# Mixer block: the short-convolution C projection moved to a seven-product block multiply, and the LRU decay rebuilt from Exp plus one Newton step

A Trainium2 kernel in Tile, reviewed for correctness before it was run.

## The reference

~~~python
import math
import jax, jax.numpy as jnp
from jax import lax
import numpy as np
D_MODEL = 2048
BATCH = 1
SEQ = 256
DEPTH = 1
D_MIX = D_MODEL
D_LRU = D_MIX // 2
D_SC = D_MIX - D_LRU
N_LRU_HEADS = 8
LRU_HEAD_DIM = D_LRU // N_LRU_HEADS
N_SC_HEADS = 8
LRU_CONV_WIDTH = 4
SC_CONV_WIDTH = 3
LRU_C = 8.0
D_FF = 5632
FFN_RESIDUAL_SCALE = 0.5
NORM_EPS = 1e-6
D_IN_PROJ = 2 * D_LRU + 3 * D_SC
kernel_name = "hawk_shortconv_macaron_hybrid"
def rms_norm(x, gain):
    xf = x.astype(jnp.float32)
    var = jnp.mean(xf * xf, axis=-1, keepdims=True)
    return (xf * lax.rsqrt(var + NORM_EPS) * gain.astype(jnp.float32)).astype(x.dtype)
def swiglu_ffn(x, w_gate, w_up, w_down):
    return (jax.nn.silu(x @ w_gate) * (x @ w_up)) @ w_down
def causal_depthwise_conv(x, w):
    K = w.shape[0]
    S = x.shape[1]
    xp = jnp.pad(x, ((0, 0), (K - 1, 0), (0, 0)))
    y = xp[:, 0:S] * w[0]
    for k in range(1, K):
        y = y + xp[:, k:k + S] * w[k]
    return y
def _lru_combine(left, right):
    a_l, b_l = left
    a_r, b_r = right
    return a_l * a_r, a_r * b_l + b_r
def rg_lru(x, w_a, b_a, w_i, b_i, lam):
    Bsz, S, W = x.shape
    xh = x.reshape(Bsz, S, N_LRU_HEADS, LRU_HEAD_DIM)
    r = jax.nn.sigmoid(jnp.einsum('bshi,hij->bshj', xh, w_a) + b_a).reshape(Bsz, S, W)
    i = jax.nn.sigmoid(jnp.einsum('bshi,hij->bshj', xh, w_i) + b_i).reshape(Bsz, S, W)
    log_a = -LRU_C * r.astype(jnp.float32) * jax.nn.softplus(-lam.astype(jnp.float32))
    a = jnp.exp(log_a)
    mult = jnp.sqrt(-jnp.expm1(2.0 * log_a))
    u = mult * (i * x).astype(jnp.float32)
    _, h = lax.associative_scan(_lru_combine, (a, u), axis=1)
    return h.astype(x.dtype)
def setup_inputs(seed: int = 0) -> dict:
    key = jax.random.key(seed)
    ks = jax.random.split(key, 32)
    f32 = jnp.float32
    def normal(k, shape, fan_in):
        return jax.random.normal(k, shape, f32) * (fan_in ** -0.5)
    def gain(k, shape):
        return 1.0 + 0.02 * jax.random.normal(k, shape, f32)
    def small(k, shape):
        return 0.01 * jax.random.normal(k, shape, f32)
    L = DEPTH
    a0 = jax.random.uniform(ks[13], (L, D_LRU), f32, 0.9, 0.999) ** (1.0 / LRU_C)
    lru_lambda = jnp.log(a0) - jnp.log1p(-a0)
    return {
        "x": jax.random.normal(ks[0], (BATCH, SEQ, D_MODEL), f32),
        "ffn1_norm": gain(ks[1], (L, D_MODEL)),
        "ffn1_w_gate": normal(ks[2], (L, D_MODEL, D_FF), D_MODEL),
        "ffn1_w_up": normal(ks[3], (L, D_MODEL, D_FF), D_MODEL),
        "ffn1_w_down": normal(ks[4], (L, D_FF, D_MODEL), D_FF),
        "mix_norm": gain(ks[5], (L, D_MODEL)),
        "w_in": normal(ks[6], (L, D_MODEL, D_IN_PROJ), D_MODEL),
        "lru_conv_w": normal(ks[7], (L, LRU_CONV_WIDTH, D_LRU), LRU_CONV_WIDTH),
        "lru_conv_b": small(ks[8], (L, D_LRU)),
        "lru_w_a": normal(ks[9], (L, N_LRU_HEADS, LRU_HEAD_DIM, LRU_HEAD_DIM), LRU_HEAD_DIM),
        "lru_b_a": small(ks[10], (L, N_LRU_HEADS, LRU_HEAD_DIM)),
        "lru_w_i": normal(ks[11], (L, N_LRU_HEADS, LRU_HEAD_DIM, LRU_HEAD_DIM), LRU_HEAD_DIM),
        "lru_b_i": small(ks[12], (L, N_LRU_HEADS, LRU_HEAD_DIM)),
        "lru_lambda": lru_lambda,
        "sc_conv_w": normal(ks[14], (L, SC_CONV_WIDTH, D_SC), SC_CONV_WIDTH),
        "lru_out_norm": gain(ks[15], (L, D_LRU)),
        "sc_out_norm": gain(ks[16], (L, D_SC)),
        "w_out": normal(ks[17], (L, D_MIX, D_MODEL), D_MIX),
        "ffn2_norm": gain(ks[18], (L, D_MODEL)),
        "ffn2_w_gate": normal(ks[19], (L, D_MODEL, D_FF), D_MODEL),
        "ffn2_w_up": normal(ks[20], (L, D_MODEL, D_FF), D_MODEL),
        "ffn2_w_down": normal(ks[21], (L, D_FF, D_MODEL), D_FF),
        "final_norm": gain(ks[22], (D_MODEL,)),
    }
def reference(x, ffn1_norm, ffn1_w_gate, ffn1_w_up, ffn1_w_down, mix_norm, w_in,
              lru_conv_w, lru_conv_b, lru_w_a, lru_b_a, lru_w_i, lru_b_i, lru_lambda,
              sc_conv_w, lru_out_norm, sc_out_norm, w_out,
              ffn2_norm, ffn2_w_gate, ffn2_w_up, ffn2_w_down, final_norm):
    for l in range(DEPTH):
        x = x + FFN_RESIDUAL_SCALE * swiglu_ffn(rms_norm(x, ffn1_norm[l]),
                                                ffn1_w_gate[l], ffn1_w_up[l], ffn1_w_down[l])
        z = rms_norm(x, mix_norm[l]) @ w_in[l]
        o = 0
        lru_x = z[..., o:o + D_LRU]; o += D_LRU
        lru_gate = z[..., o:o + D_LRU]; o += D_LRU
        sc_b = z[..., o:o + D_SC]; o += D_SC
        sc_c = z[..., o:o + D_SC]; o += D_SC
        sc_x = z[..., o:o + D_SC]
        xc = causal_depthwise_conv(lru_x, lru_conv_w[l]) + lru_conv_b[l]
        h = rg_lru(xc, lru_w_a[l], lru_b_a[l], lru_w_i[l], lru_b_i[l], lru_lambda[l])
        y_lru = h * jax.nn.gelu(lru_gate, approximate=True)
        y_sc = sc_b * causal_depthwise_conv(sc_c * sc_x, sc_conv_w[l])
        y = jnp.concatenate([rms_norm(y_lru, lru_out_norm[l]),
                             rms_norm(y_sc, sc_out_norm[l])], axis=-1)
        x = x + y @ w_out[l]
        x = x + FFN_RESIDUAL_SCALE * swiglu_ffn(rms_norm(x, ffn2_norm[l]),
                                                ffn2_w_gate[l], ffn2_w_up[l], ffn2_w_down[l])
    return rms_norm(x, final_norm)
_drawn_inputs = setup_inputs
def setup_inputs(seed=0):
    import zlib
    import numpy as np
    out = dict(_drawn_inputs(seed))
    spreads = {}
    factors = {'ffn1_norm': 4.861,
     'lru_b_a': 49.762,
     'lru_b_i': 30.866,
     'lru_out_norm': 109.378,
     'sc_out_norm': 110.947,
     'ffn2_norm': 27.404,
     'final_norm': 22.639}
    for name, (base, spread) in spreads.items():
        noise = np.random.default_rng([zlib.crc32(name.encode()), seed]).standard_normal(out[name].shape)
        drawn = base * np.exp(spread * noise) if base else spread * noise
        out[name] = __import__('jax').numpy.asarray(drawn.astype(out[name].dtype))
    for name, factor in factors.items():
        out[name] = (out[name] * factor).astype(out[name].dtype)
    return out
~~~

## The kernel before

This version passed the check below.

Parts that the change does not touch are left out, as marked.

~~~python
import math
from collections import deque
from contextlib import ExitStack
import concourse.bass as bass
import concourse.tile as tile
from concourse import mybir
from concourse._compat import with_exitstack
from concourse.masks import make_identity
F32 = mybir.dt.float32
F32R = mybir.dt.float32r
AF = mybir.ActivationFunctionType
ALU = mybir.AluOpType
AX = mybir.AxisListType
P = 128
D = 2048
S = 256
FF = 5632
NT = S // P
KD = D // P
KF = FF // P
CW = 512
NC_D = D // CW
UK = 4
NH = 8
EPS = 1e-6
SQRT_FLOOR = 2.0**-114
# ... lines 27 to 36 left out
def hybrid_block(ctx: ExitStack, tc: tile.TileContext, a: dict, out: bass.AP):
# ... lines 38 to 44 left out
    owed = [0.0]
    def defer(cost, fn):
        pending.append((cost, fn))
    def flush():
        while pending:
            pending.popleft()[1]()
    def pump(budget):
        owed[0] = min(owed[0], 0.0) + budget
        while pending and owed[0] > 0:
# ... lines 54 to 56 left out
    const = ctx.enter_context(tc.tile_pool(name="const", bufs=1, side="left"))
    splits = ctx.enter_context(tc.tile_pool(name="splits", bufs=2, side="left"))
    bigs = ctx.enter_context(tc.tile_pool(name="bigs", bufs=10, side="left"))
    stream = ctx.enter_context(tc.tile_pool(name="stream", bufs=1, side="right"))
    raws = ctx.enter_context(tc.tile_pool(name="raws", bufs=3, side="right"))
    work = ctx.enter_context(tc.tile_pool(name="work", bufs=2, side="right"))
    psum = ctx.enter_context(tc.tile_pool(name="psum", bufs=8, space=bass.MemoryType.PSUM))
    def bank(name):
        return psum.tile([P, 512], F32, tag="ps", name=name)
    def f32(ap):
        return ap.bitcast(F32)
    xres = stream.tile([P, NT, D], F32, name="xres")
# ... lines 69 to 71 left out
    ident = const.tile([P, P], F32, name="ident")
    make_identity(nc, ident)
    ones = const.tile([P, P], F32, name="ones")
    dve.memset(ones, 1.0)
    early = const.tile([P, 1], F32, name="early")
# ... lines 77 to 84 left out
    def load_vectors(group, name, engine, after=None):
        n = sum(g[2] for g in group)
        rows = const.tile([n, P], F32, name=f"rows_{name}")
        cols = const.tile([P, n], F32, name=f"cols_{name}")
# ... lines 89 to 91 left out
        for key, ap, k in group:
            engine.dma_start(rows[at : at + k, :], ap.rearrange("(r p) -> r p", p=P))
            vec[key] = cols[:, at : at + k]
            at += k
        def turn():
            pv = bank(f"pv_{name}")
            pe.transpose(pv[:, :n], rows, ident[:n, :n])
# ... lines 99 to 105 left out
    def load_more(after):
        turns.extend(
            [
                load_vectors(
# ... lines 110 to 119 left out
                    "many",
                    nc.gpsimd,
                    after,
                ),
                load_vectors(
# ... lines 125 to 128 left out
                    "conv",
                    nc.gpsimd,
                    after,
                ),
            ]
        )
    def big(name):
        return bigs.tile([P, UK, 2 * S], F32R, tag="big", name=name)
    extra = []
    turn_of = {"split": 0}
    def load(src, name, pieces=((0, UK),), loaded=None, kept=False):
        if kept:
            raw = extra[0].tile([P, UK, CW], F32, tag="kept", name=f"raw_{name}", bufs=2)
        else:
            raw = raws.tile([P, UK, CW], F32, tag="raw", name=f"raw_{name}")
        for i, e in pieces:
            sp.dma_start(raw[:, i:e, :], src[i * P : e * P].rearrange("(j p) c -> p j c", p=P))
            if loaded:
                loaded(i)
        return raw
    def split_tiles(name):
        pool, bufs = splits, 2
        if extra:
            turn_of["split"] += 1
            if turn_of["split"] % 3 == 0:
                pool, bufs = extra[0], 1
        return [pool.tile([P, UK, CW], F32R, tag=part, name=f"{part}_{name}", bufs=bufs) for part in ("hi", "lo")]
    def low_part(raw, hi, lo):
        dve.tensor_tensor(lo, raw, f32(hi), op=ALU.subtract)
    def blocks(hi, lo):
        return [(hi[:, j, :], lo[:, j, :]) for j in range(UK)]
    def parts_of(raw, name):
        hi, lo = split_tiles(name)
        for h in (slice(0, 2), slice(2, UK)):
            act.copy(hi[:, h, :], raw[:, h, :])
        low_part(raw, hi, lo)
        return blocks(hi, lo)
    def unit(src, name):
        return parts_of(load(src, name), name)
    def stationary(tile, t):
        return [(tile[:, j, t * P : (t + 1) * P], tile[:, j, S + t * P : S + (t + 1) * P]) for j in range(UK)]
    def multiply(targets, blk, apart=False, middle=None, late=None, pieces=(range(UK),), within=None):
        more = dict(skip_group_check=True) if apart else {}
        for js in pieces:
            for i, (ps, st, begin, _) in enumerate(targets):
                if within and js is pieces[-1] and i == len(targets) - 1:
                    within()
                for j in js:
                    pe.matmul(ps, st[j][0], blk[j][0], start=begin and j == 0, stop=False, **more)
                    pe.matmul(ps, st[j][1], blk[j][0], start=False, stop=False, **more)
        if middle:
            middle()
        for i, (ps, st, _, end) in enumerate(targets):
            if late and i == len(targets) - 1:
                late()
            for j in range(UK):
                pe.matmul(ps, st[j][0], blk[j][1], start=False, stop=end and j == UK - 1, **more)
    class Norm:
        def __init__(self, name, gain):
            self.name, self.gain = name, gain
            self.xT = [None] * (KD // UK)
            self.ss = work.tile([P, NT, NC_D], F32, tag="ss", name=f"ss_{name}")
        def squares(self, c, ts=range(NT)):
            for t in ts:
                junk = work.tile([P, CW], F32, tag="junk", name=f"junk_{self.name}_{c}_{t}", bufs=1)
                act.activation(
                    junk, xres[:, t, c * CW : (c + 1) * CW], AF.Square, accum_out=self.ss[:, t, c : c + 1]
                )
        def transposed(self, k, src, whole):
            pt = bank(f"pt_{self.name}_{k}")[:, :S]
            for t in range(NT):
                pe.transpose(pt[:, t * P : (t + 1) * P], src[t], ident)
            g = self.gain[:, k : k + 1]
            hi, lo = whole[:, k % UK, :S], whole[:, k % UK, S:]
            return [
                lambda: act.activation(hi, pt, AF.Copy, scale=g),
                lambda: dve.scalar_tensor_tensor(lo, pt, g, f32(hi), op0=ALU.mult, op1=ALU.subtract),
            ]
        def turn(self, ks):
            for k in ks:
                if k % UK == 0:
                    self.xT[k // UK] = big(f"xT_{self.name}_{k // UK}")
                for part in self.transposed(k, [xres[:, t, k * P : (k + 1) * P] for t in range(NT)], self.xT[k // UK]):
                    part()
        def turn_in_steps(self, c, src, whole):
            made = [self.transposed(UK * c + j, [z[:, j * P : (j + 1) * P] for z in src], whole) for j in range(UK)]
            return [lambda i=i: [m[i]() for m in made] for i in range(2)]
        def later(self, c, turn=True):
            if turn:
                defer(1.6, lambda: self.turn(range(4 * c, 4 * c + 4)))
            defer(0.1, lambda: self.squares(c))
        def factor(self):
            tot = work.tile([P, NT], F32, tag="tot", name=f"tot_{self.name}")
            dve.reduce_sum(tot, self.ss, axis=AX.X)
            self.r = inv_sqrt(tot, D, self.name)
        def diagonals(self):
            self.diag = [work.tile([P, P], F32, tag="diag", name=f"diag_{self.name}_{t}") for t in range(NT)]
            for t in range(NT):
                dve.tensor_scalar(self.diag[t], ident, self.r[:, t : t + 1], None, op0=ALU.mult)
        def rows(self):
            pb = bank(f"pb_{self.name}")
            for t in range(NT):
                pe.matmul(pb[:, t * P : (t + 1) * P], ones, self.diag[t], start=True, stop=True)
            self.bc = work.tile([P, S], F32, tag="bc", name=f"bc_{self.name}")
            dve.tensor_copy(self.bc, pb[:, :S])
    def inv_sqrt(tot, n, name, w=NT):
        def t(tag):
            return work.tile([P, w], F32, tag=f"{tag}{w}", name=f"{tag}_{name}")
        v, s, y, q, r = (t(tag) for tag in "vsyqr")
        dve.tensor_scalar(v, tot, 1.0 / n, EPS, op0=ALU.mult, op1=ALU.add)
        act.activation(s, v, AF.Sqrt)
        dve.reciprocal(y, s)
        dve.tensor_tensor(q, y, y, op=ALU.mult)
        dve.scalar_tensor_tensor(q, q, -0.5, v, op0=ALU.mult, op1=ALU.mult)
        dve.scalar_tensor_tensor(r, q, 1.5, y, op0=ALU.add, op1=ALU.mult)
        return r
    def columns(w, c0, xT, name):
        ps = [bank(f"ps_{name}_{f}") for f in range(4)]
        for u in range(KD // UK):
            blk = unit(w[u * UK * P : (u + 1) * UK * P, c0 : c0 + CW], f"{name}_{u}")
            for part in range(2):
                for j in range(UK):
                    x = xT[u][:, j, :]
                    for f in range(4):
                        wf = blk[j][part][:, f * P : (f + 1) * P]
                        if part == 0:
                            pe.matmul(ps[f], wf, x, start=u == 0 and j == 0, stop=False)
                        else:
                            end = u == KD // UK - 1 and j == UK - 1
                            pe.matmul(ps[f][:, :S], wf, x[:, :S], start=False, stop=end)
            pump(1.5)
        return ps
    def product(w, c, us, y, name, stagger=False, between=None):
        ps = [bank(f"ps_{name}_{t}") for t in range(NT)]
        cs = slice(c * CW, (c + 1) * CW)
        late = []
        for i, u in enumerate(us):
            blk = unit(w[u * UK * P : (u + 1) * UK * P, cs], f"{name}_{u}")
            begin, end = i == 0, i == len(us) - 1
            if stagger and i >= len(us) - 2:
                late.append((u, blk, begin, end))
            else:
                multiply([(ps[t], stationary(y(u), t), begin, end) for t in range(NT)], blk)
            if between:
                between(i)
            pump(1.5)
        for t in range(NT):
            for i, (u, blk, begin, end) in enumerate(late):
                if t < NT - 1:
                    multiply([(ps[t], stationary(y(u), t), begin, end)], blk)
                elif not end:
                    multiply([(ps[t], stationary(y(u), t), begin, i == len(late) - 2)], blk)
                else:
# ... lines 282 to 284 left out
        return ps
    def seven_of(sf, x0, x1, v, spare, parts, meanwhile=None):
        a11, a12, a21, a22 = v[0, 0], v[0, 1], v[1, 0], v[1, 1]
        parts = dict(zip((4, 5, 6, 2), parts))
        quads = {4: spare, 5: a11, 6: a21, 2: a12}
        sf.update({0: stationary(x0, 0), 1: stationary(x1, 0), 3: stationary(x1, 1)})
        def high(i):
            hi, lo = parts[i]
            act.copy(hi, quads[i])
            sf[i] = [(hi[:, j, :], lo[:, j, :]) for j in range(UK)]
        def low(i):
            hi, lo = parts[i]
            dve.tensor_tensor(lo, quads[i], f32(hi), op=ALU.subtract)
        def two():
            dve.tensor_tensor(a21, a11, a21, op=ALU.subtract)
            dve.tensor_tensor(a11, spare, a11, op=ALU.subtract)
        def last():
            dve.tensor_tensor(a12, a12, a11, op=ALU.subtract)
        dve.tensor_tensor(spare, a21, a22, op=ALU.add)
        high(4)
        if meanwhile:
            meanwhile()
        low(4)
        return two, last, high, low
    def quad(tile):
        return tile.rearrange("p (j c) -> p j c", j=UK)
    def seven(w, rows, cols, sf, xs, name, keep, done, between=None, early=False, own=None):
        apart = {}
        if own:
            a, c = (bank(f"ps_{name}_{n}") for n in "ac")
            apart.update({(t, 1): bank(f"ps_{name}_x{t}1") for t in range(NT)})
            d, e = bank(f"ps_{name}_d"), None
            apart.update({(t, 0): bank(f"ps_{name}_x{t}0") for t in range(NT)})
        else:
            a, c, e, d = (bank(f"ps_{name}_{n}") for n in "aced")
        def get(u, n, kept=False):
            src = w[u * UK * P : (u + 1) * UK * P, cols[n] : cols[n] + CW]
            return load(src, f"{name}_{u}{n}", kept=kept)
        (r0, r1), two = rows, len(xs) > 1
        w11, w12 = get(r0, 0, True), get(r0, 1, True)
        b2, w22 = get(xs[0][0], 1), get(r1, 1)
        b3 = get(xs[1][0], 1) if two else None
        a2, w21 = get(xs[0][0], 0), get(r1, 0)
        a3 = get(xs[1][0], 0) if two else None
        def snap(ps, n):
            s = keep(f"{n}_{name}")
            act.copy(s, ps)
            return s
        def product_of(i, raw, ps, begin=False, end=True, blk=None):
            multiply([(ps, sf[i], begin, end)], blk or parts_of(raw, f"{name}_p{i}"), True)
        def usual(i, raw, n, *targets, first=None):
            blk = first or parts_of(raw, f"{name}_x{i}{n}")
            if own:
                last = i == len(xs) - 1
                targets = [(apart[t, n], t, i == 0, last) for t in range(NT)]
            multiply([(ps, stationary(xs[i][1], t), b, z) for ps, t, b, z in targets], blk, True)
            if own and last:
                for t in range(NT):
                    own(t, n, apart[t, n])
        product_of(0, w11, a, True)
        dve.tensor_tensor(w11, w12, w11, op=ALU.subtract)
        if early:
            between("first sum")
        product_of(4, w11, c, True)
        blk = None
        if early:
            between("second product")
            hi, lo = split_tiles(f"{name}_x01")
            act.copy(hi, b2)
# ... lines 354 to 404 left out
    def ffn(tag, norm, after, opening=False):
        with tc.tile_pool(name=f"ffn{tag}", bufs=1, side="left") as fp:
            extra.append(fp)
            wg, wu, wd = (a[f"ffn{tag}_w_{s}"][0] for s in ("gate", "up", "down"))
            def keep(name, dt=F32):
                return fp.tile([P, CW], dt, tag="keep", name=name, bufs=13)
# ... lines 411 to 427 left out
            def settle():
                while waiting:
                    turn_hidden(*waiting.pop(0))
            units, vs, sf, xn = {}, {}, {}, {}
            def scaled(c):
# ... lines 433 to 442 left out
            def scale_banks(m, engine):
                for t in range(NT):
# ... lines 445 to 447 left out
                    else:
                        dve.tensor_scalar(ps[m, t], ps[m, t], r, None, op0=ALU.mult)
            def room(u):
                for t in range(NT):
                    vs[t, u] = quad(keep(f"v{tag}_{u}_{t}"))
            def plain(u):
                x = f32(norm.xT[u])
                room(u)
                for t in range(NT):
                    dve.tensor_tensor(
                        vs[t, u], x[:, :, t * P : (t + 1) * P], x[:, :, S + t * P : S + (t + 1) * P], op=ALU.add
                    )
            def scale(u):
                for t in range(NT):
                    f = norm.bc[:, t * P : (t + 1) * P].unsqueeze(1).to_broadcast([P, UK, P])
# ... lines 463 to 499 left out
            ps = {(m, t): bank(f"ps_{m}{tag}_0_{t}") for m in "gu" for t in range(NT)}
            def first(u, m):
                return f"{m}{tag}_0_{u}", {"g": wg, "u": wu}[m][u * UK * P : (u + 1) * UK * P, :CW]
            def joint(u, m, blk, *more):
                x = norm.xT[u] if u < 2 else units[u]
                multiply([(ps[m, t], stationary(x, t), u == 0, u % 2 == 1) for t in range(NT)], blk, True, *more)
            def begin():
                raw, parts = {}, {}
                ends = ((0, 2), (2, UK))
                def fetch(u, m, pieces=((0, UK),), loaded=None):
                    n, src = first(u, m)
                    raw[u, m] = load(src, n, pieces, loaded)
                    parts[u, m] = split_tiles(n)
                def high(u, m, pieces=ends):
                    for i, e in pieces:
                        act.copy(parts[u, m][0][:, i:e, :], raw[u, m][:, i:e, :])
                def low(u, m, pieces=((0, UK),)):
                    for i, e in pieces:
                        low_part(*(z[:, i:e, :] for z in [raw[u, m]] + parts[u, m]))
                def mm(u, m, *more):
                    joint(u, m, blocks(*parts[u, m]), *more)
                def turn(c):
                    norm.xT[c] = big(f"xT_{norm.name}_{c}")
                    return norm.turn_in_steps(c, [xres[:, t, c * CW : (c + 1) * CW] for t in range(NT)], norm.xT[c])
# ... lines 524 to 615 left out
            def first_hidden():
                for t in range(NT):
                    sg = keep(f"sg{tag}_0_{t}")
                    act.activation(sg, ps["g", t], AF.Silu)
                    dve.tensor_tensor(sg, ps["u", t], sg, op=ALU.mult)
                    waiting.append((0, t, sg, False))
                if opening:
                    load_more(sg)
            if not opening:
                first_hidden()
            def down(last):
                us = sorted(set(hidden) | {w[0] for w in waiting})
                m, n = us[-2:]
                def update(c, t, *parts):
                    xr = xres[:, t, c * CW : (c + 1) * CW]
                    for p in parts:
# ... lines 632 to 647 left out
                for c in (0, 3):
# ... lines 649 to 659 left out
                    if c == 0:
# ... lines 661 to 677 left out
                        got = {}
                        def add(t, b, ps, tiles):
                            got[t, b] = [ps] + tiles
                            if (0, b) in got and (1, b) in got:
# ... lines 682 to 691 left out
            for s in range(5):
                cs = (CW + 2 * s * CW, 2 * CW + 2 * s * CW)
                sg = {}
                def total(ps, tiles):
                    for p in tiles[1:]:
                        dve.tensor_tensor(tiles[0], tiles[0], p, op=ALU.add)
# ... lines 698 to 700 left out
                    return tiles[0]
                def gate(t, n, ps, tiles):
                    g = total(ps, tiles)
                    sg[t, n] = tiles[0] if tiles else keep(f"z{tag}_{s}")
                    act.activation(sg[t, n], g, AF.Silu)
                def up(t, n, ps, tiles):
                    dve.tensor_tensor(sg[t, n], total(ps, tiles), sg[t, n], op=ALU.mult)
                    if (t, n) == (1, 0):
                        settle()
                    waiting.append((1 + 2 * s + n, t, sg[t, n], s % 2 == 0))
                def meanwhile(i):
                    if opening and s == 0:
# ... lines 713 to 719 left out
                        elif i == "third sum":
                            last()
                            high(2)
                        elif i == "third low":
                            low(2)
                        elif i == "fifth product":
                            Engine.pinned = False
                        elif i == "sixth product":
                            first_hidden()
                    elif i == 1:
                        settle()
                    elif s == 0 and i == 0:
                        sums()
                seven(wg, (0, 1), cs, sf, xs, f"g{tag}_{s}", keep, gate, meanwhile, opening and s == 0)
                sp.held = False
                seven(
                    wu, (0, 1), cs, sf, xs, f"u{tag}_{s}", keep, up,
                    (lambda i: settle() if i == 1 else None) if opening and s == 0 else None,
                )
                if s % 2 == 0:
                    down(s == 4)
            extra.clear()
    def small(name):
        return const.tile([P, NH], F32, name=name)
    sp2, hba, hbi = small("sp2"), small("hba"), small("hbi")
    def prepare():
        for t in turns:
            t()
        lam = vec["lru_lambda"]
        m, e, den, sr, s2, pl = (small(f"lam_{n}") for n in ("abs", "exp", "den", "s", "s2", "poly"))
        act.activation(m, lam, AF.Abs)
        act.activation(e, m, AF.Exp, scale=-1.0)
        dve.tensor_scalar(den, e, 2.0, None, op0=ALU.add)
        dve.reciprocal(den, den)
        dve.tensor_tensor(sr, e, den, op=ALU.mult)
        dve.tensor_tensor(s2, sr, sr, op=ALU.mult)
        dve.tensor_scalar(pl, s2, 2.0 / 17, None, op0=ALU.mult)
        for d in (15, 13, 11, 9, 7, 5, 3):
            dve.scalar_tensor_tensor(pl, pl, 2.0 / d, s2, op0=ALU.add, op1=ALU.mult)
        dve.scalar_tensor_tensor(pl, pl, 2.0, sr, op0=ALU.add, op1=ALU.mult)
        dve.tensor_scalar(sp2, lam, -2.0, 0.0, op0=ALU.mult, op1=ALU.max)
        dve.scalar_tensor_tensor(sp2, pl, 2.0, sp2, op0=ALU.mult, op1=ALU.add)
        dve.tensor_scalar(hba, vec["lru_b_a"], 0.5, None, op0=ALU.mult)
        dve.tensor_scalar(hbi, vec["lru_b_i"], 0.5, None, op0=ALU.mult)
    n1 = Norm("n1", vec["ffn1_norm"])
    held = {}
    def to_mixer(c, t):
        if t == 0:
            if c == 0:
                held["nm"] = Norm("nm", vec["mix_norm"])
        else:
            held["nm"].later(c)
    ffn(1, n1, to_mixer, True)
    nm = held["nm"]
    acc = const.tile([P, 2, S], F32, name="acc")
    yT, yv = [], []
    with tc.tile_pool(name="mixer", bufs=1, side="left") as mp, tc.tile_pool(name="mixw", bufs=2, side="left") as mw:
        wgate = {}
        def gate_weights(key, src):
            raw = raws.tile([P, NH, P], F32, tag="raw", name=f"rawgate_{key}")
            nc.sync.dma_start(raw, src.rearrange("h i j -> i h j"))
            both = bigs.tile([P, 2, NH, P], F32R, tag="big", name=f"gate_{key}")
            hi, lo = both[:, 0], both[:, 1]
            act.copy(hi, raw)
            dve.tensor_tensor(lo, raw, f32(hi), op=ALU.subtract)
            wgate[key] = (hi, lo)
        bc2 = mp.tile([P, S], F32, name="bc2")
        w_in = a["w_in"][0]
        cw, scw = vec["lru_conv_w"], vec["sc_conv_w"]
        zx, gv, hs, vs, ds, ts, cc, ys, xcs = ({} for _ in range(9))
        def tmp(tag, name, w=S, dt=F32, bufs=2):
            return mw.tile([P, w], dt, tag=tag, name=f"{tag}_{name}", bufs=bufs)
        def halves(ps, name):
            b = tmp("half", name, bufs=4)
            act.copy(b, ps[:, S:])
            return b
        def conv_lru(q):
            z = zx.pop(q)
            xc = tmp("xc", q, bufs=3)
            act.activation(
                xc, z[:, :S], AF.Identity, scale=cw[:, q : q + 1], bias=vec["lru_conv_b"][:, q : q + 1]
            )
            for kk in range(1, 4):
                w1 = cw[:, 8 * kk + q : 8 * kk + q + 1]
                dve.scalar_tensor_tensor(xc, z[:, kk : kk + S], w1, xc, op0=ALU.mult, op1=ALU.add)
            xcs[q] = xc
        def gates(q):
            xc = xcs.pop(q)
            xs = tmp("xs", q, 2 * S, F32R)
            act.copy(xs[:, :S], xc)
            dve.tensor_tensor(xs[:, S:], xc, f32(xs[:, :S]), op=ALU.subtract)
            th = {}
            for g, hb in (("a", hba), ("i", hbi)):
                hi, lo = wgate[g]
                pg = bank(f"pgate_{g}_{q}")
                pe.matmul(pg[:, :S], hi[:, q, :], xs[:, :S], start=True, stop=False)
                pe.matmul(pg[:, :S], hi[:, q, :], xs[:, S:], start=False, stop=False)
                pe.matmul(pg[:, :S], lo[:, q, :], xs[:, :S], start=False, stop=True)
                th[g] = tmp(f"th{g}", q, bufs=1)
                act.activation(th[g], pg[:, :S], AF.Tanh, bias=hb[:, q : q + 1], scale=0.5)
            T = hs[q]
            sp = sp2[:, q : q + 1]
            act.activation(T, th["a"], AF.Tanh, bias=sp, scale=sp)
            v = vs[q // 4][:, (q % 4) * S : (q % 4 + 1) * S]
            dve.scalar_tensor_tensor(v, th["i"], 1.0, xc, op0=ALU.add, op1=ALU.mult)
        def roots(half):
            T = ts[half]
            d = tmp("d", half, 4 * S, bufs=1)
            dve.tensor_scalar(d, T, 1.0, None, op0=ALU.add)
            dve.tensor_scalar(T, T, SQRT_FLOOR, None, op0=ALU.max)
            act.activation(T, T, AF.Sqrt)
            ds[half] = d
        def inverse(q):
            d = ds[q // 4][:, (q % 4) * S : (q % 4 + 1) * S]
            dve.reciprocal(d, d)
        def drive(half):
            T, v, d = ts[half], vs[half], ds[half]
            dve.tensor_tensor(v, v, d, op=ALU.mult)
            dve.tensor_tensor(v, v, T, op=ALU.mult)
            dve.tensor_scalar(d, d, 2.0, -1.0, op0=ALU.mult, op1=ALU.add)
        def scan(q):
            o = slice((q % 4) * S, (q % 4 + 1) * S)
            d, v = ds[q // 4][:, o], vs[q // 4][:, o]
            dve.tensor_tensor_scan(hs[q], d, v, 0.0, op0=ALU.mult, op1=ALU.add)
        def finish(y, k, gain, grp, first):
            sq = tmp("ysq", k)
            act.activation(sq, y, AF.Square)
            ac = acc[:, grp, :]
            if first:
                dve.tensor_copy(ac, sq)
            else:
                dve.tensor_tensor(ac, ac, sq, op=ALU.add)
            hi, lo = yT[k // UK][:, k % UK, :S], yT[k // UK][:, k % UK, S:]
            act.activation(hi, y, AF.Copy, scale=gain)
            if grp == 0:
                if not yv:
                    yv.append(bigs.tile([P, UK, 2 * S], F32, tag="big", name="yv"))
                u = k // UK
                act.activation(yv[0][:, k % UK, u * S : (u + 1) * S], y, AF.Copy, scale=gain)
            dve.scalar_tensor_tensor(lo, y, gain, f32(hi), op0=ALU.mult, op1=ALU.subtract)
        def gelu(q):
            g = gv.pop(q)
            g2 = tmp("g2", q)
            act.activation(g2, g, AF.Square)
            act.activation(g2, g2, AF.Copy, scale=0.044715, bias=1.0)
            dve.tensor_tensor(g2, g2, g, op=ALU.mult)
            act.activation(g2, g2, AF.Tanh, scale=math.sqrt(2.0 / math.pi))
            dve.scalar_tensor_tensor(g2, g2, 1.0, g, op0=ALU.add, op1=ALU.mult)
            dve.scalar_tensor_tensor(g2, g2, 0.5, hs.pop(q), op0=ALU.mult, op1=ALU.mult)
            finish(g2, q, vec["lru_out_norm"][:, q : q + 1], 0, q == 0)
        def conv_short(q):
            z = cc.pop(q)
            dve.tensor_tensor(z[:, 2:], z[:, 2:], bc2, op=ALU.mult)
            y = tmp("y", q, bufs=8)
            act.activation(y, z[:, :S], AF.Copy, scale=scw[:, q : q + 1])
            for kk in range(1, 3):
                w1 = scw[:, 8 * kk + q : 8 * kk + q + 1]
                dve.scalar_tensor_tensor(y, z[:, kk : kk + S], w1, y, op0=ALU.mult, op1=ALU.add)
            dve.tensor_tensor(y, y, bc, op=ALU.mult)
            ys[q] = y
        def lru_x(ps, half):
            qs = range(4 * half, 4 * half + 4)
            for f, q in enumerate(qs):
                z = tmp("zx", q, S + 3, bufs=4)
                nc.gpsimd.memset(z[:, :3], 0.0)
                b = halves(ps[f], f"x{q}")
                dve.tensor_tensor(b, ps[f][:, :S], b, op=ALU.add)
                dve.tensor_tensor(z[:, 3:], b, bc, op=ALU.mult)
                zx[q] = z
            ts[half] = tmp("T", half, 4 * S)
            vs[half] = tmp("v", half, 4 * S, bufs=1)
            for q in qs:
                hs[q] = ts[half][:, (q % 4) * S : (q % 4 + 1) * S]
                defer(1.2, lambda q=q: conv_lru(q))
                defer(0.8, lambda q=q: gates(q))
            defer(1.2, lambda: roots(half))
            for q in qs:
                defer(1.7, lambda q=q: inverse(q))
            defer(2.8, lambda: drive(half))
            for q in qs:
                defer(0.6, lambda q=q: scan(q))
        def lru_gate(ps, half):
            for f in range(4):
                q = 4 * half + f
                g = tmp("g", q, bufs=4)
                b = halves(ps[f], f"g{q}")
                dve.tensor_tensor(g, ps[f][:, :S], b, op=ALU.add)
                dve.tensor_tensor(g, g, bc, op=ALU.mult)
                gv[q] = g
                defer(1.9, lambda q=q: gelu(q))
        def sc_c(ps, half):
            for f in range(4):
                q = 4 * half + f
                c = tmp("cc", q, S + 2, bufs=5)
                nc.gpsimd.memset(c[:, :2], 0.0)
                act.copy(c[:, 2:], ps[f][:, S:])
                dve.tensor_tensor(c[:, 2:], ps[f][:, :S], c[:, 2:], op=ALU.add)
                cc[q] = c
        def sc_x(ps, half):
            for f in range(4):
                q = 4 * half + f
                c = cc[q][:, 2:]
                b = halves(ps[f], f"sx{q}")
                dve.tensor_tensor(b, ps[f][:, :S], b, op=ALU.add)
                dve.tensor_tensor(c, b, c, op=ALU.mult)
                defer(1.5, lambda q=q: conv_short(q))
        def sc_b(ps, half):
            if any(4 * half + f not in ys for f in range(4)):
                flush()
            for f in range(4):
                q = 4 * half + f
                y = ys.pop(q)
                b = halves(ps[f], f"b{q}")
                dve.tensor_tensor(b, ps[f][:, :S], b, op=ALU.add)
                dve.tensor_tensor(y, b, y, op=ALU.mult)
                defer(0.8, lambda q=q, y=y: finish(y, NH + q, vec["sc_out_norm"][:, q : q + 1], 1, q == 0))
        order = [
            (lru_x, 0, 0), (lru_x, 0, 1), (sc_c, 3, 0), (lru_gate, 1, 0), (sc_x, 4, 0),
            (lru_gate, 1, 1), (sc_c, 3, 1), (sc_x, 4, 1), (sc_b, 2, 0), (sc_b, 2, 1),
        ]
        for i, (use, part, half) in enumerate(order):
            ps = columns(w_in, part * (D // 2) + half * CW, nm.xT, f"in_{part}_{half}")
            if i == 0:
                flush()
                nm.factor()
                nm.diagonals()
                nm.rows()
                bc = nm.bc
                dve.tensor_tensor(bc2, bc, bc, op=ALU.mult)
                gate_weights("a", a["lru_w_a"][0])
                gate_weights("i", a["lru_w_i"][0])
                yT += [big(f"yT_{u}") for u in range(KD // UK)]
            use(ps, half)
        n2 = Norm("n2", vec["ffn2_norm"])
        w_out = a["w_out"][0]
        rs = []
        def add(c, t, g, *parts):
            xr = xres[:, t, c * CW : (c + 1) * CW]
            for p in parts:
                dve.scalar_tensor_tensor(xr, p, rs[g][:, t : t + 1], xr, op0=ALU.mult, op1=ALU.add)
        for g in range(2):
            if g == 1:
                flush()
            ps = product(w_out, 0, (2 * g, 2 * g + 1), yT.__getitem__, f"o0_{g}")
            pst = bank(f"pst_{g}")
            for t in range(NT):
                pe.matmul(pst[:, t : t + 1], acc[:, g, t * P : (t + 1) * P], ones[:, :1], start=True, stop=True)
            tot = work.tile([P, NT], F32, tag="tot", name=f"tot_y{g}")
            dve.tensor_copy(tot, pst[:, :NT])
            rs.append(inv_sqrt(tot, D // 2, f"y{g}"))
            for t in range(NT):
                add(0, t, g, ps[t])
        n2.later(0)
    with tc.tile_pool(name="outs", bufs=1, side="left") as op:
        extra.append(op)
        def snapshot(name):
            return op.tile([P, CW], F32, tag="snap", name=name, bufs=4)
# ... lines 977 to 980 left out
        spare = quad(op.tile([P, CW], F32, name="yspare"))
        two, last_sum, high, low = seven_of(so, yT[0], yT[1], quads, spare, halves_of)
        def part(i):
            high(i)
            low(i)
# ... lines 986 to 999 left out
        def added(c):
            left[c] -= 1
            if not left[c]:
                n2.later(c, c < 2)
        def done(t, n, ps, tiles):
            add(2 - n, t, 0, *([] if ps is None else [ps]), *tiles)
            added(2 - n)
        def own(t, n, ps):
            add(2 - n, t, 1, ps)
            added(2 - n)
# ... lines 1010 to 1013 left out
    fss = const.tile([P, NT, NC_D], F32, name="fss")
    ov = out.rearrange("(t p) d -> p t d", p=P)
    def last(c, t):
        if c == 0 and t == 0:
            held["fin"] = bigs.tile([P, D], F32, tag="big", name="fin")
# ... lines 1019 to 1023 left out
        junk = work.tile([P, CW], F32, tag="junk", name=f"junk_f_{c}_{t}", bufs=1)
        act.activation(junk, xr, AF.Square, accum_out=part)
        def single(tag):
            return work.tile([P, 1], F32, tag=tag, name=f"{tag}_{t}")
# ... lines 1028 to 1036 left out
    def close(t, y3, h, n):
        fin, w = held["fin"], CW // n
        def single(tag):
            return work.tile([P, 1], F32, tag=tag, name=f"{tag}_{t}_{h}")
        o = slice(D - CW + h * w, D - CW + (h + 1) * w)
        part = single("part")
        junk = work.tile([P, CW], F32, tag="junk", name=f"junk_f_{t}_{h}", bufs=1)
# ... lines 1044 to 1067 left out
_INS = [
# ... lines 1069 to 1073 left out
def kernel(**inputs):
# ... lines 1075 to 1081 left out
    for name in _INS:
        v = _np.ascontiguousarray(inputs[name])
        arrays[f"in_{name}_dram"] = v
        args[name] = nc.dram_tensor(
            f"in_{name}_dram", v.shape, _mybir.dt.from_np(v.dtype), kind="ExternalInput"
        ).ap()
    o = nc.dram_tensor("out_0_dram", (1, S, D), F32, kind="ExternalOutput").ap()
# ... lines 1089 to 1093 left out
~~~

## The change

The change computes the `sc_c` slice of the input projection with the same seven-product scheme the FFN uses, so one product in eight is saved in units 0 and 1. It builds operand sums from an exact fp32 copy of the activations times the norm gain, scales token-major results by r squared, and transposes them back to feature-major on TensorE. The long VectorE reciprocals in the LRU are replaced by an `Exp` estimate of the decay refined by one Newton step. Buffers are shared (`v`, `d`, `y`, `bigs`) so that the added storage still fits.

~~~diff
--- before.py
+++ after.py
@@ -136,10 +136,12 @@
         return bigs.tile([P, UK, 2 * S], F32R, tag="big", name=name)
     extra = []
     turn_of = {"split": 0}
     def load(src, name, pieces=((0, UK),), loaded=None, kept=False):
-        if kept:
+        if kept and extra:
             raw = extra[0].tile([P, UK, CW], F32, tag="kept", name=f"raw_{name}", bufs=2)
+        elif kept:
+            raw = bigs.tile([P, UK, CW], F32, tag="big", name=f"raw_{name}")
         else:
             raw = raws.tile([P, UK, CW], F32, tag="raw", name=f"raw_{name}")
         for i, e in pieces:
             sp.dma_start(raw[:, i:e, :], src[i * P : e * P].rearrange("(j p) c -> p j c", p=P))
@@ -186,8 +188,9 @@
     class Norm:
         def __init__(self, name, gain):
             self.name, self.gain = name, gain
             self.xT = [None] * (KD // UK)
+            self.exact = None
             self.ss = work.tile([P, NT, NC_D], F32, tag="ss", name=f"ss_{name}")
         def squares(self, c, ts=range(NT)):
             for t in ts:
                 junk = work.tile([P, CW], F32, tag="junk", name=f"junk_{self.name}_{c}_{t}", bufs=1)
@@ -199,12 +202,16 @@
             for t in range(NT):
                 pe.transpose(pt[:, t * P : (t + 1) * P], src[t], ident)
             g = self.gain[:, k : k + 1]
             hi, lo = whole[:, k % UK, :S], whole[:, k % UK, S:]
-            return [
+            parts = [
                 lambda: act.activation(hi, pt, AF.Copy, scale=g),
                 lambda: dve.scalar_tensor_tensor(lo, pt, g, f32(hi), op0=ALU.mult, op1=ALU.subtract),
             ]
+            if self.exact is not None and k < 2 * UK:
+                v = self.exact[:, k % UK, k // UK * S : (k // UK + 1) * S]
+                parts.append(lambda: act.activation(v, pt, AF.Copy, scale=g))
+            return parts
         def turn(self, ks):
             for k in ks:
                 if k % UK == 0:
                     self.xT[k // UK] = big(f"xT_{self.name}_{k // UK}")
@@ -241,9 +248,9 @@
         dve.tensor_tensor(q, y, y, op=ALU.mult)
         dve.scalar_tensor_tensor(q, q, -0.5, v, op0=ALU.mult, op1=ALU.mult)
         dve.scalar_tensor_tensor(r, q, 1.5, y, op0=ALU.add, op1=ALU.mult)
         return r
-    def columns(w, c0, xT, name):
+    def columns(w, c0, xT, name, first=None):
         ps = [bank(f"ps_{name}_{f}") for f in range(4)]
         for u in range(KD // UK):
             blk = unit(w[u * UK * P : (u + 1) * UK * P, c0 : c0 + CW], f"{name}_{u}")
             for part in range(2):
@@ -255,9 +262,11 @@
                             pe.matmul(ps[f], wf, x, start=u == 0 and j == 0, stop=False)
                         else:
                             end = u == KD // UK - 1 and j == UK - 1
                             pe.matmul(ps[f][:, :S], wf, x[:, :S], start=False, stop=end)
-            pump(1.5)
+            if u == 0 and first:
+                first()
+            pump(1.9)
         return ps
     def product(w, c, us, y, name, stagger=False, between=None):
         ps = [bank(f"ps_{name}_{t}") for t in range(NT)]
         cs = slice(c * CW, (c + 1) * CW)
@@ -307,9 +316,9 @@
         low(4)
         return two, last, high, low
     def quad(tile):
         return tile.rearrange("p (j c) -> p j c", j=UK)
-    def seven(w, rows, cols, sf, xs, name, keep, done, between=None, early=False, own=None):
+    def seven(w, rows, cols, sf, xs, name, keep, done, between=None, early=False, own=None, factor=None):
         apart = {}
         if own:
             a, c = (bank(f"ps_{name}_{n}") for n in "ac")
             apart.update({(t, 1): bank(f"ps_{name}_x{t}1") for t in range(NT)})
@@ -327,9 +336,12 @@
         a2, w21 = get(xs[0][0], 0), get(r1, 0)
         a3 = get(xs[1][0], 0) if two else None
         def snap(ps, n):
             s = keep(f"{n}_{name}")
-            act.copy(s, ps)
+            if factor:
+                act.activation(s, ps, AF.Copy, scale=factor[n])
+            else:
+                act.copy(s, ps)
             return s
         def product_of(i, raw, ps, begin=False, end=True, blk=None):
             multiply([(ps, sf[i], begin, end)], blk or parts_of(raw, f"{name}_p{i}"), True)
         def usual(i, raw, n, *targets, first=None):
@@ -740,9 +752,9 @@
                     down(s == 4)
             extra.clear()
     def small(name):
         return const.tile([P, NH], F32, name=name)
-    sp2, hba, hbi = small("sp2"), small("hba"), small("hbi")
+    sp2, sn4, hba, hbi = small("sp2"), small("sn4"), small("hba"), small("hbi")
     def prepare():
         for t in turns:
             t()
         lam = vec["lru_lambda"]
@@ -758,16 +770,18 @@
             dve.scalar_tensor_tensor(pl, pl, 2.0 / d, s2, op0=ALU.add, op1=ALU.mult)
         dve.scalar_tensor_tensor(pl, pl, 2.0, sr, op0=ALU.add, op1=ALU.mult)
         dve.tensor_scalar(sp2, lam, -2.0, 0.0, op0=ALU.mult, op1=ALU.max)
         dve.scalar_tensor_tensor(sp2, pl, 2.0, sp2, op0=ALU.mult, op1=ALU.add)
+        dve.tensor_scalar(sn4, sp2, -2.0, None, op0=ALU.mult)
         dve.tensor_scalar(hba, vec["lru_b_a"], 0.5, None, op0=ALU.mult)
         dve.tensor_scalar(hbi, vec["lru_b_i"], 0.5, None, op0=ALU.mult)
     n1 = Norm("n1", vec["ffn1_norm"])
     held = {}
     def to_mixer(c, t):
         if t == 0:
             if c == 0:
                 held["nm"] = Norm("nm", vec["mix_norm"])
+                held["nm"].exact = bigs.tile([P, UK, 2 * S], F32, tag="big", name="xv")
         else:
             held["nm"].later(c)
     ffn(1, n1, to_mixer, True)
     nm = held["nm"]
@@ -782,12 +796,11 @@
             hi, lo = both[:, 0], both[:, 1]
             act.copy(hi, raw)
             dve.tensor_tensor(lo, raw, f32(hi), op=ALU.subtract)
             wgate[key] = (hi, lo)
-        bc2 = mp.tile([P, S], F32, name="bc2")
         w_in = a["w_in"][0]
         cw, scw = vec["lru_conv_w"], vec["sc_conv_w"]
-        zx, gv, hs, vs, ds, ts, cc, ys, xcs = ({} for _ in range(9))
+        zx, gv, hs, vs, ds, ts, cc, ys, yh, xcs = ({} for _ in range(10))
         def tmp(tag, name, w=S, dt=F32, bufs=2):
             return mw.tile([P, w], dt, tag=tag, name=f"{tag}_{name}", bufs=bufs)
         def halves(ps, name):
             b = tmp("half", name, bufs=4)
@@ -817,27 +830,29 @@
                 pe.matmul(pg[:, :S], lo[:, q, :], xs[:, :S], start=False, stop=True)
                 th[g] = tmp(f"th{g}", q, bufs=1)
                 act.activation(th[g], pg[:, :S], AF.Tanh, bias=hb[:, q : q + 1], scale=0.5)
             T = hs[q]
-            sp = sp2[:, q : q + 1]
+            sp, sn = sp2[:, q : q + 1], sn4[:, q : q + 1]
+            if q % 4 == 0:
+                vs[q // 4] = tmp("v", q // 4, 4 * S, bufs=1)
+                ds[q // 4] = tmp("d", q // 4, 4 * S, bufs=1)
             act.activation(T, th["a"], AF.Tanh, bias=sp, scale=sp)
+            act.activation(ds[q // 4][:, (q % 4) * S : (q % 4 + 1) * S], th["a"], AF.Exp, bias=sn, scale=sn)
             v = vs[q // 4][:, (q % 4) * S : (q % 4 + 1) * S]
             dve.scalar_tensor_tensor(v, th["i"], 1.0, xc, op0=ALU.add, op1=ALU.mult)
-        def roots(half):
-            T = ts[half]
-            d = tmp("d", half, 4 * S, bufs=1)
-            dve.tensor_scalar(d, T, 1.0, None, op0=ALU.add)
+        def inverse(half):
+            T, d = ts[half], ds[half]
+            act.activation(d, d, AF.Copy, scale=0.5, bias=0.5)
+            e = tmp("y", f"e{half}", 4 * S)
+            dve.scalar_tensor_tensor(e, T, 1.0, d, op0=ALU.add, op1=ALU.mult)
+            dve.scalar_tensor_tensor(d, e, 2.0, d, op0=ALU.subtract, op1=ALU.mult)
             dve.tensor_scalar(T, T, SQRT_FLOOR, None, op0=ALU.max)
             act.activation(T, T, AF.Sqrt)
-            ds[half] = d
-        def inverse(q):
-            d = ds[q // 4][:, (q % 4) * S : (q % 4 + 1) * S]
-            dve.reciprocal(d, d)
         def drive(half):
             T, v, d = ts[half], vs[half], ds[half]
-            dve.tensor_tensor(v, v, d, op=ALU.mult)
+            dve.scalar_tensor_tensor(v, v, -1.0, d, op0=ALU.mult, op1=ALU.mult)
             dve.tensor_tensor(v, v, T, op=ALU.mult)
-            dve.tensor_scalar(d, d, 2.0, -1.0, op0=ALU.mult, op1=ALU.add)
+            dve.tensor_scalar(d, d, -2.0, -1.0, op0=ALU.mult, op1=ALU.add)
         def scan(q):
             o = slice((q % 4) * S, (q % 4 + 1) * S)
             d, v = ds[q // 4][:, o], vs[q // 4][:, o]
             dve.tensor_tensor_scan(hs[q], d, v, 0.0, op0=ALU.mult, op1=ALU.add)
@@ -868,10 +883,11 @@
             dve.scalar_tensor_tensor(g2, g2, 0.5, hs.pop(q), op0=ALU.mult, op1=ALU.mult)
             finish(g2, q, vec["lru_out_norm"][:, q : q + 1], 0, q == 0)
         def conv_short(q):
             z = cc.pop(q)
-            dve.tensor_tensor(z[:, 2:], z[:, 2:], bc2, op=ALU.mult)
-            y = tmp("y", q, bufs=8)
+            if q % 4 == 0:
+                yh[q // 4] = tmp("y", q // 4, 4 * S)
+            y = yh[q // 4][:, (q % 4) * S : (q % 4 + 1) * S]
             act.activation(y, z[:, :S], AF.Copy, scale=scw[:, q : q + 1])
             for kk in range(1, 3):
                 w1 = scw[:, 8 * kk + q : 8 * kk + q + 1]
                 dve.scalar_tensor_tensor(y, z[:, kk : kk + S], w1, y, op0=ALU.mult, op1=ALU.add)
@@ -886,16 +902,13 @@
                 dve.tensor_tensor(b, ps[f][:, :S], b, op=ALU.add)
                 dve.tensor_tensor(z[:, 3:], b, bc, op=ALU.mult)
                 zx[q] = z
             ts[half] = tmp("T", half, 4 * S)
-            vs[half] = tmp("v", half, 4 * S, bufs=1)
             for q in qs:
                 hs[q] = ts[half][:, (q % 4) * S : (q % 4 + 1) * S]
                 defer(1.2, lambda q=q: conv_lru(q))
                 defer(0.8, lambda q=q: gates(q))
-            defer(1.2, lambda: roots(half))
-            for q in qs:
-                defer(1.7, lambda q=q: inverse(q))
+            defer(3.1, lambda: inverse(half))
             defer(2.8, lambda: drive(half))
             for q in qs:
                 defer(0.6, lambda q=q: scan(q))
         def lru_gate(ps, half):
@@ -906,16 +919,61 @@
                 dve.tensor_tensor(g, ps[f][:, :S], b, op=ALU.add)
                 dve.tensor_tensor(g, g, bc, op=ALU.mult)
                 gv[q] = g
                 defer(1.9, lambda q=q: gelu(q))
-        def sc_c(ps, half):
-            for f in range(4):
-                q = 4 * half + f
-                c = tmp("cc", q, S + 2, bufs=5)
-                nc.gpsimd.memset(c[:, :2], 0.0)
-                act.copy(c[:, 2:], ps[f][:, S:])
-                dve.tensor_tensor(c[:, 2:], ps[f][:, :S], c[:, 2:], op=ALU.add)
-                cc[q] = c
+        si = {}
+        quads = {(t, u): nm.exact[:, :, u * S + t * P : u * S + (t + 1) * P] for t in range(NT) for u in range(2)}
+        def operands():
+            pair = [big(f"xis_{i}") for i in range(2)]
+            parts = [(b[:, :, o : o + P], b[:, :, o + P : o + S]) for b in pair for o in (0, S)]
+            spare = quad(tmp("xs", "spare", 2 * S, F32R).bitcast(F32))
+            two, last, high, low = seven_of(si, nm.xT[0], nm.xT[1], quads, spare, parts)
+            def part(i):
+                high(i)
+                low(i)
+            two()
+            part(5)
+            part(6)
+            last()
+            part(2)
+        def sc_c():
+            r2 = work.tile([P, NT], F32, tag="r2", name="r2")
+            dve.tensor_tensor(r2, nm.r, nm.r, op=ALU.mult)
+            rt = [r2[:, t : t + 1] for t in range(NT)]
+            room = [tmp(tag, "snap", 4 * S, bufs=1)[:, o : o + CW] for tag in "vd" for o in (0, CW)]
+            free = list(room)
+            z = {}
+            def turn(n):
+                for f in range(0, 4, 2):
+                    pt = bank(f"pt_c{n}_{f}")
+                    for i in range(2):
+                        for t in range(NT):
+                            o = i * S + t * P
+                            pe.transpose(pt[:, o : o + P], z[t, n][:, (f + i) * P : (f + i + 1) * P], ident)
+                    for i in range(2):
+                        q = 4 * (1 - n) + f + i
+                        c = tmp("cc", q, S + 2, bufs=8)
+                        nc.gpsimd.memset(c[:, :2], 0.0)
+                        act.copy(c[:, 2:], pt[:, i * S : (i + 1) * S])
+                        cc[q] = c
+            def done(t, n, ps, tiles):
+                for p in tiles[1:]:
+                    dve.tensor_tensor(tiles[0], tiles[0], p, op=ALU.add)
+                    free.append(p)
+                if tiles:
+                    z[t, n] = tiles[0]
+                    dve.scalar_tensor_tensor(z[t, n], ps, rt[t], z[t, n], op0=ALU.mult, op1=ALU.add)
+                else:
+                    z[t, n] = free.pop()
+                    act.activation(z[t, n], ps, AF.Copy, scale=rt[t])
+                if (t, n) == (1, 0):
+                    turn(1)
+            c0 = 3 * (D // 2)
+            seven(
+                w_in, (0, 1), (c0 + CW, c0), si, [(u, nm.xT[u]) for u in (2, 3)], "in_c", lambda name: free.pop(0), done,
+                factor={"s1": rt[0], "s5": rt[1], "u2": rt[0], "u3": rt[1]},
+            )
+            return lambda: turn(0)
         def sc_x(ps, half):
             for f in range(4):
                 q = 4 * half + f
                 c = cc[q][:, 2:]
@@ -933,24 +991,29 @@
                 dve.tensor_tensor(b, ps[f][:, :S], b, op=ALU.add)
                 dve.tensor_tensor(y, b, y, op=ALU.mult)
                 defer(0.8, lambda q=q, y=y: finish(y, NH + q, vec["sc_out_norm"][:, q : q + 1], 1, q == 0))
         order = [
-            (lru_x, 0, 0), (lru_x, 0, 1), (sc_c, 3, 0), (lru_gate, 1, 0), (sc_x, 4, 0),
-            (lru_gate, 1, 1), (sc_c, 3, 1), (sc_x, 4, 1), (sc_b, 2, 0), (sc_b, 2, 1),
+            (lru_x, 0, 0), (lru_x, 0, 1), (lru_gate, 1, 0), (sc_x, 4, 0), (lru_gate, 1, 1), (sc_x, 4, 1),
+            (sc_b, 2, 0), (sc_b, 2, 1),
         ]
+        operands()
+        behind = None
         for i, (use, part, half) in enumerate(order):
-            ps = columns(w_in, part * (D // 2) + half * CW, nm.xT, f"in_{part}_{half}")
+            ps = columns(w_in, part * (D // 2) + half * CW, nm.xT, f"in_{part}_{half}", behind)
+            behind = None
             if i == 0:
                 flush()
                 nm.factor()
                 nm.diagonals()
                 nm.rows()
                 bc = nm.bc
-                dve.tensor_tensor(bc2, bc, bc, op=ALU.mult)
+                use(ps, half)
+                behind = sc_c()
                 gate_weights("a", a["lru_w_a"][0])
                 gate_weights("i", a["lru_w_i"][0])
                 yT += [big(f"yT_{u}") for u in range(KD // UK)]
-            use(ps, half)
+            else:
+                use(ps, half)
         n2 = Norm("n2", vec["ffn2_norm"])
         w_out = a["w_out"][0]
         rs = []
         def add(c, t, g, *parts):
~~~

## The check

The check is the build for the chip, then a run in the instruction-level simulator with its race detector on. The run must end, and the outputs must be finite and agree with the reference within bounds. The ways it can end:

A. it passes
B. a data race: two accesses to the same memory (SBUF, PSUM or DRAM) that nothing orders, a PSUM bank conflict among them
C. a semaphore race: a wait that different increments can meet, or an increment or clear that is not ordered with a wait and can change what the wait sees
D. deadlock or hang: instructions wait on each other for ever, whether the build finds the cycle, the simulator stops, or the run times out
E. NaN or inf turns up in an output or on the way
F. wrong values: finite, but they differ from the reference by more than the check allows
G. a read of memory that was never written or still holds another tile's data, or an access out of bounds
H. the build refuses the kernel: no space, an operand or instruction that the hardware rules do not allow, or a check of the builder such as low-precision accumulation
I. the chip stops the program with an error

## The review, before the run

**Big slots (10).** In code order the new tiles are `xv`, `xis_0`, `xis_1` and two kept raws. During the last `down`, four hidden units, three `xT_nm` and `xv` make 8. In the mixer, 4 `xT_nm` + `xv` + 2 `xis` + 2 kept = 9. `gate_a` takes the tenth slot, and `gate_i` takes the one `xv` leaves after `operands()`. Later 4 `xT_nm` + 2 gates + 4 `yT` = 10. `yv` is first written in `gelu(0)`, queued behind every `gates(q)`, so the gate slots come back. Safe.

**Is `nm.xT[1]` set when `operands()` runs?** This place deserves the least trust, because `turn` is deferred and `operands()` precedes the flush. `down` visits column 0, then the seven-product columns 1 and 2, then column 3. The last product pumps four times at 1.5:
- pump 1 runs a turn (owed -0.1);
- pump 2 runs squares and a turn (-0.3);
- pump 3 runs squares and the third turn.

Units 0 to 2 therefore exist, and `xv` is completely written (k 0..7 cover 4 x 512 columns). Only unit 3 is pending; it is emitted at the first pump of `columns`.

**Shared `v`/`d` tiles (bufs=1).** `room` supplies four 512-column slices for `s1`, `s5`, `u2`, `u3`. C22 takes two tiles, so `free.append(p)` returns one before C21, which has no tiles, calls `free.pop()`. That order is inferred, since part of `seven` is omitted. It agrees with `e = None` in the own case, and with the FFN's `tiles[0] if tiles else keep(...)`. `gates(0)` claims `v` and `d` next. `turn(0)` runs through `first()` ahead of the pump that reaches `gates(0)`, so every reader of the snapshots is emitted earlier. Half 1's `v` and `d` follow half 0's scans in the queue.

**Deferred order.** `wgate` is filled after `sc_c()`, so a pump inside `seven` would break; the visible pumps are only in `product` and `columns`. With 1.9 per unit, all four `conv_lru`/`gates` pairs of half 0 are emitted before `lru_x` half 1 reuses the `zx` slots. `g` for q=4 is written before `gelu(0)` is emitted, but the old order did that too and passed.

**Other tags.**
- `y` has two slots for `e0`, `e1`, `yh[0]`, `yh[1]`, in that order; each `e` dies inside `inverse`.
- `work` tag `r2` coincides with `inv_sqrt`'s `f"{tag}{w}"` for r with w=2. Shapes match, and the sequence n1, nm, r2, y0, y1 never needs more than two live.
- `cc` has eight slots for eight tiles.

**PSUM.** `seven` holds four banks and each `turn` uses two. `lru_x` drains its four first. `done` and `turn` evacuate everything with ACT or DVE. The third read of `pt` adds only tracked accesses to a bank already shared by ACT and DVE; the Trainium skill's PSUM page says such reads must be kept apart, and Tile does that.

**SBUF.** By tag, the mixer needs about 58.7 KB. The visible FFN pool alone needs 26 + 16 + 16 KiB = 59.4 KB in the same place, so it fits. Pool `mp` is now empty, which should be harmless.

**Layout.** `cols` are `(c0 + CW, c0)` and `q = 4 * (1 - n) + f + i`, so n=1 gives q 0..3. Transposes land at `i * S + t * P`, matching the two copies. Snapshot factors follow the token block: `s1`, `u2` for t=0 and `s5`, `u3` for t=1. r squared now enters through c, and `bc2` disappears from `conv_short`.

**Numerics.** With x = sp2(1+th), T = tanh x and a = exp(-2x), so (1+a)/2 = 1/(1+T). `(e - 2) * d` gives -1/(1+T). `drive` negates it for v, and `-2d - 1` gives a. T is read for `e` before the floor and `Sqrt`. The Trainium skill's ScalarE page measures Exp within 165 ULP; one Newton step squares that away. Rounding remains near 2e-7, close to the reciprocal it replaces.

Chances: A 83, B 1, C 1, D 4, E 1, F 4, G 1, H 5, I 0.

Forecast: A

## The result

The version deadlocked.

~~~text
DeadlockException: Deadlock detected!
Tile xc_3_5967 (needed by I-5968, InstActivation from kernel.py::33) is waiting for a slot of tag 'xc' of pool 'mixw' (bufs=3); all of that tag's slots are held by xc_0_5779, xc_1_5843, xc_2_5905.
Tile v_snap_5407 (needed by I-5466, InstActivation from kernel.py::33) is waiting for a slot of tag 'v' of pool 'mixw' (bufs=1); all of that tag's slots are held by v_snap_5406.
Tile zx_7_6008 (needed by I-6009, InstMemset from kernel.py::900) is waiting for a slot of tag 'zx' of pool 'mixw' (bufs=4); all of that tag's slots are held by zx_3_5397, zx_4_5990, zx_5_5996, zx_6_6002.
Tile hi_in_c_p6_5545 (needed by I-5547, InstTensorCopy from kernel.py::33) is waiting for a slot of tag 'hi' of pool 'splits' (bufs=2); all of that tag's slots are held by hi_in_c_x01_5467, hi_in_c_x11_5515.
Tile xs_2_5910 (needed by I-5911, InstTensorCopy from kernel.py::33) is waiting for a slot of tag 'xs' of pool 'mixw' (bufs=2); all of that tag's slots are held by xs_0_5784, xs_1_5848.
Tile raw_in_c_30_5428 (needed by I-5429, InstDMACopy from kernel.py::33) is waiting for a slot of tag 'raw' of pool 'raws' (bufs=3); all of that tag's slots are held by raw_in_c_10_5426, raw_in_c_11_5420, raw_in_c_20_5424.
If the tiles on a line above must be live at the same time, raise bufs= for their tag or give some of them another tag.
  line 1152, in kernel: with _tile.TileContext(nc) as tc:
~~~

## The repair

A later version passed the same check. Against the failing version:

~~~diff
--- before.py
+++ after.py
@@ -933,20 +933,20 @@
             two()
             part(5)
             part(6)
             last()
             part(2)
         def sc_c():
             r2 = work.tile([P, NT], F32, tag="r2", name="r2")
             dve.tensor_tensor(r2, nm.r, nm.r, op=ALU.mult)
             rt = [r2[:, t : t + 1] for t in range(NT)]
-            room = [tmp(tag, "snap", 4 * S, bufs=1)[:, o : o + CW] for tag in "vd" for o in (0, CW)]
-            free = list(room)
+            room = [tmp(tag, "snap", 4 * S, bufs=1) for tag in "vd"]
+            free = [b[:, o : o + CW] for b in room for o in (0, CW)]
             z = {}
             def turn(n):
                 for f in range(0, 4, 2):
                     pt = bank(f"pt_c{n}_{f}")
                     for i in range(2):
                         for t in range(NT):
                             o = i * S + t * P
                             pe.transpose(pt[:, o : o + P], z[t, n][:, (f + i) * P : (f + i + 1) * P], ident)
                     for i in range(2):
~~~

## Why

**The fault** is one line in `sc_c`:

`room = [tmp(tag, "snap", 4 * S, bufs=1)[:, o : o + CW] for tag in "vd" for o in (0, CW)]`

The call to `tmp` is in the element of the comprehension, so it runs once for each pair of tag and offset. That makes four tiles: two of tag `v` and two of tag `d`, each `4 * S` = 1024 columns wide, with one slot per tag. The first tile of each tag lends only columns 0..511 and the second only columns 512..1023. The two halves that were meant to share one buffer belong to two different tiles.

**Order of events.** `free` holds the slices in order: first `v` tile, second `v` tile, first `d` tile, second `d` tile. `seven` takes its snapshot room with `lambda name: free.pop(0)`.

1. The first snapshot is written into the first `v` tile, the holder `v_snap_5406`. That write takes the only `v` slot.
2. The next snapshot goes to the second `v` tile, the waiter `v_snap_5407`. The tool names its writer `I-5466, InstActivation`, which fits `act.activation(s, ps, AF.Copy, scale=factor[n])` in `snap`.
3. The holder gives up its slot only after its last access. The visible reads of a snapshot are in `done` and in the transposes of `turn`. The holder is created and written first, but its last use needs work that needs the second snapshot. That snapshot needs the holder's slot, so the wait closes on itself.

By the same count the two `d` tiles could collide at the fourth snapshot, if the third is still live then. The message does not list them.

**The other lines of the message** can mostly be read as consequences. `hi_in_c_p6_5545` and `raw_in_c_30_5428` are stalled inside the same `seven`. The other three waiting tiles are written after `sc_c()` in code order:

- `gate_weights` takes tiles of tag `raw`, and these stand behind `raw_in_c_30_5428`, so the tiles in `wgate` are never filled.
- The gate matmuls that read `xs_0` and `xs_1` therefore cannot run, and `xs_2` finds both slots held.
- `xc_2` is read by the copy into `xs_2`, and `xc_0` and `xc_1` wait on gates that cannot finish. `xc_3` therefore finds three slots held.
- `conv_lru(3)` reads `zx_3` and writes `xc_3`, so `zx_3` stays live and `zx_7` has no slot.

Raising `bufs` on `xc`, `xs` or `zx` would leave the wait on `v` in place (not run).

**The repair** changes exactly two lines. `room = [tmp(tag, "snap", 4 * S, bufs=1) for tag in "vd"]` makes one tile per tag, and `free = [b[:, o : o + CW] for b in room for o in (0, CW)]` cuts each into its two halves. Since `4 * S` equals `2 * CW`, the four slices fill the two slots exactly. No second `v` or `d` tile competes with a live first one before the gates claim those tags. This cures the cause at no cost in memory, and the version passes the same check. The repair contains no other change, so the rest of the rewrite, the Newton step and the `bigs` sharing included, was left as it was.

**Not settled.** The snapshot order and the matmuls that hold `hi_in_c_x01_5467` and `hi_in_c_x11_5515` stand in lines left out. The exact last link back to `v_snap_5406` is inferred from the message and from the passing repair.

## On a chip

No program reaches a chip: the exception is raised while the kernel is being built, at `with _tile.TileContext(nc) as tc:`. The wait is nevertheless a real circular need for one slot, not an excess of caution in the checker, because the second tile has no other memory to go to. This rests on the code and the tool message; no skill page is needed.

## The review in hindsight

The step that went wrong is "`room` supplies four 512-column slices for `s1`, `s5`, `u2`, `u3`." It stands under the heading "Shared `v`/`d` tiles (bufs=1)", yet it counts slices and not tiles. It assumed without checking that the two slices of a tag are halves of one buffer.

The line itself shows otherwise. `tmp(...)` is evaluated inside the comprehension, under both `for tag in "vd"` and `for o in (0, CW)`, which gives four calls for two single-slot tags. Counting calls against `bufs=1`, and asking whether the first two `free.pop(0)` results are live together, would have exposed the fault. The review itself names four snapshots for the four slices, so two of them had to come from two different tiles of the single-slot tag `v`.

The review went on to check what happens between these snapshots and `gates(0)`, a later contest for the same slots, and passed over the contest inside `room`. It placed least trust in whether `nm.xT[1]` exists when `operands()` runs, and the failing run reported nothing there. Deadlock was given 4 of 100.

## What to carry to other kernels

Where a pool tile is allocated inside a comprehension or loop, count how many times the allocating call runs, and compare that with `bufs` for the tag. Slicing the result of the call gives slices of different tiles, not of one. When several pieces are meant to share a single-slot buffer, allocate it once, bind it to a name and cut it afterwards. In a slot deadlock with many lines, check early whether some tag's waiter and holder come from one evaluation of the same statement, as `v_snap_5406` and `v_snap_5407` do here.
